# A change to a kernel

A Trainium2 kernel in Tile. Each change is traced through the code before it is run; then its result is given, and at the end why.

## The inputs

From the reference program:

~~~python
D_MODEL = 2048
BATCH = 1
SEQ = 256
DEPTH = 2
GRID_W = 64
CTX_LEN = 256
N_MIXERS = 4
ROPE_BASE = 10000.0
EPS = 1e-6
NEG_INF = -1e30
BLOCK = 128
HEAD_DIM = 128
SWA_HEADS = D_MODEL // HEAD_DIM
SWA_KV_HEADS = SWA_HEADS // 4
SWA_WINDOW = BLOCK
SWA_WIDTH = SWA_HEADS * HEAD_DIM
SWA_IN = SWA_WIDTH + 2 * SWA_KV_HEADS * HEAD_DIM + SWA_WIDTH
MLA_HEADS = D_MODEL // HEAD_DIM
MLA_Q_RANK = 512
MLA_KV_RANK = 256
MLA_NOPE = 128
MLA_ROPE = 64
MLA_V = 128
MLA_WIDTH = MLA_HEADS * MLA_V
MLA_IN = MLA_Q_RANK + MLA_KV_RANK + MLA_ROPE + MLA_WIDTH
HYENA_WIDTH = D_MODEL
HYENA_ORDER = 2
HYENA_BANDS = 16
HYENA_EMB = 1 + 2 * HYENA_BANDS
HYENA_HIDDEN = 64
HYENA_CONV = 3
HYENA_DECAY_TARGET = 1e-2
HYENA_FAST_DECAY = 0.3
HYENA_SLOW_DECAY = 1.5
HYENA_IN = (HYENA_ORDER + 1) * HYENA_WIDTH + HYENA_WIDTH
DIFF_HEADS = D_MODEL // (2 * HEAD_DIM)
DIFF_WIDTH = DIFF_HEADS * 2 * HEAD_DIM
DIFF_IN = 4 * DIFF_WIDTH
~~~

The reference program's inputs, by name, type and shape:

~~~text
x: float32 [1, 256, 2048]
c: float32 [1, 2048]
ctx: float32 [1, 256, 2048]
c_ctx: float32 [2048]
norm_g: float32 [2, 2048]
ada_w: float32 [2, 2048, 6144]
ada_b: float32 [2, 6144]
swa_w_in: float32 [1, 2048, 5120]
swa_q_g: float32 [1, 128]
swa_k_g: float32 [1, 128]
swa_sink: float32 [1, 16]
swa_w_out: float32 [1, 2048, 2048]
mla_w_in: float32 [1, 2048, 2880]
mla_qa_g: float32 [1, 512]
mla_kva_g: float32 [1, 256]
mla_w_qb: float32 [1, 512, 3072]
mla_w_kvb: float32 [1, 256, 4096]
mla_qn_nope_g: float32 [1, 128]
mla_qn_pe_g: float32 [1, 64]
mla_kn_nope_g: float32 [1, 128]
mla_kn_pe_g: float32 [1, 64]
mla_w_out: float32 [1, 2048, 2048]
hyena_w_in: float32 [0, 2048, 8192]
hyena_conv_w: float32 [0, 3, 6144]
hyena_conv_b: float32 [0, 6144]
hyena_f_w1: float32 [0, 33, 64]
hyena_f_b1: float32 [0, 64]
hyena_f_w2: float32 [0, 64, 64]
hyena_f_b2: float32 [0, 64]
hyena_f_freq: float32 [0, 2, 64]
hyena_f_w3: float32 [0, 64, 8192]
hyena_skip: float32 [0, 2, 2048]
hyena_w_out: float32 [0, 2048, 2048]
diff_w_in: float32 [0, 2048, 8192]
diff_q_g: float32 [0, 128]
diff_k_g: float32 [0, 128]
diff_lq1: float32 [0, 128]
diff_lk1: float32 [0, 128]
diff_lq2: float32 [0, 128]
diff_lk2: float32 [0, 128]
diff_subln_g: float32 [0, 256]
diff_w_out: float32 [0, 2048, 2048]
~~~

## The kernel

This version passes the check below. Parts that the changes do not touch are left out, as marked.

~~~python
# ... lines 1 to 3 stand in the diff
import concourse.bass as bass
import concourse.tile as tile
from concourse import mybir
from concourse.bass_utils import run_bass_kernel_spmd
from concourse._compat import with_exitstack
F32 = mybir.dt.float32
F32R = mybir.dt.float32r
BF16 = mybir.dt.bfloat16
AF = mybir.ActivationFunctionType
ALU = mybir.AluOpType
AX = mybir.AxisListType.X
PSUM = bass.MemoryType.PSUM
P = 128
KT = 16
D = 2048
NX = 256
# ... lines 20 to 25 left out
POOL = 0.0
# ... lines 27 to 34 left out
LAT_TQ = 2.061
FRAC = [0.32, 0.64, 0.82, 1.0]
G1, G1CUT = 0.9, 29
XONLY = 9
WB = 3
# ... lines 40 to 45 stand in the diff
def _win_pieces():
    out = []
    for k0, nk in GROUPS:
        for c in range(6):
            for u in range(0, nk, 2):
                out.append((k0 + u, min(2, nk - u), c))
# ... lines 52 to 74 stand in the diff
    def small(n, tag):
        return sp.tile([P, n], F32, tag=tag, name=nm(tag), bufs=6)
    def mmps():
        return pm.tile([P, 512], F32, tag="mm", name=nm("mm"))
    def tpps():
        return ps_.tile([P, 512], F32, tag="s", name=nm("tp"))
    def sps():
        return ps_.tile([P, 512], F32, tag="s", name=nm("s"))
    def htile(dt=F32R):
        return hp.tile([P, 512], dt, tag="h", name=nm("h"))
    def atile(dt=F32):
        return ap_.tile([P, 512], dt, tag="acc", name=nm("acc"))
    def ktile(dt=F32R):
        return bp.tile([P, 512], dt, tag="k", name=nm("k"))
    def qtile(dt=F32R):
        return bp.tile([P, 512], dt, tag="q", name=nm("q"), bufs=4)
    def ntile(dt=F32):
        return sp.tile([P, 256], dt, tag="kn", name=nm("kn"), bufs=3)
    def f(t):
        return t.bitcast(F32)
    def split(src, hi, lo):
        S.copy(hi, src)
        V.tensor_tensor(lo, src, f(hi), op=ALU.subtract)
    clock = [0.0]
    pend = []
    queue = []
# ... lines 101 to 116 stand in the diff
    def defer(us, fn, key=None):
        pend.append((clock[0] + us, fn, key))
    def run_due():
        while True:
            due = [e for e in pend if e[0] <= clock[0]]
# ... lines 122 to 124 left out
            pend.remove(e)
            e[1]()
    def ensure(key):
        for e in [x for x in pend if x[2] == key]:
            if e in pend:
                pend.remove(e)
                e[1]()
    def flush():
        while pend:
            e = min(pend, key=lambda x: x[0])
            pend.remove(e)
            e[1]()
    def piece(src, n, gen, split_it=True, key=None):
        queue.append(dict(src=src, n=n, gen=gen, split=split_it, key=key))
    def call(fn, key=None):
        queue.append(dict(src=None, gen=fn, key=key))
    def ahead():
        i = head[0]
        wk = {"w": AHEAD_DMA if i >= FIRST else -1, "k": AHEAD_K}
        n = {"w": 0, "k": 0}
        for j in range(i, min(len(queue), i + 40)):
            t = queue[j]
            if t["src"] is None:
                continue
            kind = t.get("kind", "w")
            if "raw" not in t and n[kind] <= wk[kind]:
                if kind == "w":
# ... lines 152 to 158 stand in the diff
            t = queue[j]
            if t["src"] is None or not t["split"]:
                continue
            if n > AHEAD_SPLIT or "raw" not in t:
                break
            if "w" not in t:
                c = t["n"]
                hi = wp.tile([P, 1024], F32R, tag="whi", name=nm("whi"), bufs=2)
                lo = wp.tile([P, 1024], F32R, tag="wlo", name=nm("wlo"), bufs=2)
                S.copy(hi[:, :c], t["raw"][:, :c])
                cut = c - int(c * t.get("pool", POOL)) // 64 * 64
                if cut:
                    V.tensor_tensor(lo[:, :cut], t["raw"][:, :cut], f(hi[:, :cut]), op=ALU.subtract)
                if cut < c:
                    G.tensor_tensor(lo[:, cut:c], t["raw"][:, cut:c], f(hi[:, cut:c]),
                                    op=ALU.subtract)
                t["w"] = (hi, lo)
            n += 1
    def step():
        if cur[0] is None:
            if head[0] >= len(queue):
                return False
            t = queue[head[0]]
            if t.get("wait") and t["wait"] not in done:
# ... lines 183 to 190 left out
            args = t["w"] if t["split"] else (t["raw"],)
# ... lines 192 to 212 left out
    def until(key):
        while key not in done:
            run_due()
            if not step():
                if not pend:
                    raise AssertionError(key)
                e = min(pend, key=lambda x: x[0])
                pend.remove(e)
                e[1]()
    def rsq(dst, src, n, eps):
        V.tensor_scalar(dst, src, eps, None, ALU.add)
        G.tensor_tensor(dst, dst, mhalf[:, :n], op=ALU.pow)
    mhalf = cp.tile([P, 16], F32, tag="mhalf", name="mhalf")
    V.memset(mhalf, -0.5)
    ones = cp.tile([P, P], F32, tag="ones", name="ones")
    V.memset(ones, 1.0)
    cc = const("cc", [P, 2, KT])
    ident = const("ident", [P, P])
    sil = cp.tile([P, KT, 32], F32, tag="sil", name="sil")
    V.memset(sil, 0.0)
    ce = tmp()[:, :2 * KT]
    cev = ce.rearrange("p (v k) -> p v k", v=2)
    S.activation(cev, cc, AF.Exp, scale=-1.0)
    V.tensor_scalar(ce, ce, 1.0, None, ALU.add)
    V.reciprocal(ce, ce)
    V.tensor_tensor(sil[:, :, 0:2], cc.rearrange("p v k -> p k v"),
                    cev.rearrange("p v k -> p k v"), op=ALU.mult)
    xk = {}
# ... lines 241 to 247 stand in the diff
            sq = tmp()
            S.activation(sq, t, AF.Square)
            V.tensor_tensor(ssq[kt % 2], ssq[kt % 2], sq, op=ALU.add)
    V.tensor_tensor(ssq[0], ssq[0], ssq[1], op=ALU.add)
    adab = const("adab", [P, 2, 48])
    normg = const("normg", [P, 2, KT])
    ada = [cp.tile([P, 2, 48], F32, tag=f"ada{i}", name=f"ada{i}") for i in range(2)]
    def ada_finish(ps, layer, cols, m, then):
        sb = tmp()
        V.tensor_copy(sb[:, :m * P], ps[:, :m * P])
        def later():
            tp = tpps()
            if len(cols) == 2:
                for i in range(2):
                    mm(tp[:, :64], sb[:, :P], ident[:, 64 * i:64 * (i + 1)], i == 0, i == 1)
# ... lines 263 to 266 left out
            for j, cs in enumerate(cols):
                i = 0
                while i < len(cs):
                    e = i + 1
                    while e < len(cs) and cs[e] == cs[e - 1] + 1:
                        e += 1
                    c0, n = cs[i], e - i
                    V.tensor_tensor(ada[layer][:, :, c0:c0 + n], tpv[:, 32 * j:32 * j + 2, i:e],
                                    adab[:, layer, c0:c0 + n].unsqueeze(1).to_broadcast([P, 2, n]),
                                    op=ALU.add)
                    i = e
            then()
        return later
    def ada_g(layer, k0, b):
        sl = slice(16 + k0, 16 + k0 + b)
        V.scalar_tensor_tensor(ada[layer][:, :, sl], ada[layer][:, :, sl], 1.0,
# ... lines 283 to 291 stand in the diff
        n = m * P
        off = sum(P * KT * 2 * x[1] * P for x in BATCHES[:bi])
        box = {}
        out = []
        def gen(q):
            def g(w):
                if q == 0:
                    box["ps"] = sps()
                    box["w"] = []
                r = 512 // n
                half = 4 // ng
# ... lines 303 to 311 stand in the diff
        for q in range(npc):
            src = a["ada0"][off + q * P * 512:off + (q + 1) * P * 512].rearrange("(p n) -> p n", p=P)
            out.append(dict(src=src, n=512, gen=gen(q), split=False, key=None, kind="k"))
        def fin():
            cols = []
            for j in range(ng):
                cols.append([k0 + nt if nt < b else 16 + k0 + nt - b
                             for nt in range(j * m, (j + 1) * m)])
            defer(LAT_ADA, ada_finish(box["ps"], 0, cols, m, lambda: ada_g(0, k0, b)), ("ada0", bi))
        out.append(dict(src=None, gen=fin, key=None))
        return out
    def ada_rest_tasks(sec, hf):
        box = {}
        out = []
        def gen(ck):
# ... lines 327 to 334 stand in the diff
            out.append(dict(src=a["ada1"][sec, hf, ck], n=1024, gen=gen(ck), split=False, key=None))
        def fin():
            cols = [[16 * sec + 8 * hf + 2 * j + i for i in range(2)] for j in range(4)]
            then = (lambda: ada_g(1, 8 * hf, 8)) if sec == 1 else (lambda: None)
            defer(LAT_ADA, ada_finish(box["ps"], 1, cols, 2, then), ("ada1", sec))
        out.append(dict(src=None, gen=fin, key=None))
        return out
    gv = {}
    def gate_prepare(layer, nv, alloc):
        gv[layer] = dict(cb=[])
        def one(i):
            def g():
                if i == 0:
                    gv[layer]["acc"] = ntile()[:, :64 * nv].rearrange("p (v n q) -> p v n q", v=nv, n=KT)
# ... lines 349 to 355 stand in the diff
                gv[layer]["cb"].append(t)
            return dict(src=None, gen=g, key=None)
        return [one(i) for i in range(4 * nv)]
    def gate0_tile(i):
# ... lines 360 to 362 left out
        return sp.tile([P, 512], F32, tag=tag, name=nm("cb"), bufs=3 if tag == "p" else 2)
    def gate_ada_tasks(layer, nv):
        out = []
        def gen(n, hf):
            def g(w):
                for q in range(2):
                    for v in range(nv):
# ... lines 370 to 373 left out
                        V.scalar_tensor_tensor(jk, w[:, sl], 0.5, cb, op0=ALU.mult, op1=ALU.mult,
                                               accum_out=gv[layer]["acc"][:, v, n, c0:c0 + 1])
# ... lines 376 to 378 left out
        for n in range(KT):
            for hf in range(2):
                out.append(dict(src=a["adag"][layer, n, hf], n=1024, gen=gen(n, hf), split=False,
# ... lines 382 to 385 left out
                V.tensor_reduce(d[:, v], gv[layer]["acc"][:, v], axis=AX, op=ALU.add)
            V.tensor_tensor(d, d, adab[:, layer, 32:48].unsqueeze(1).to_broadcast([P, nv, KT]),
                            op=ALU.add)
        out.append(dict(src=None, gen=fin, key=("adag", layer)))
# ... lines 390 to 425 left out
        S.activation(dst_hi, t, AF.Identity, bias=ad[:, v, kt:kt + 1])
        V.scalar_tensor_tensor(dst_lo, t, ad[:, v, kt:kt + 1], f(dst_hi),
                               op0=ALU.add, op1=ALU.subtract)
    box = {}
    h = {}
    def make_h0(kt):
        hi, lo = htile(), htile()
        for v in range(2):
            vs = slice(v * NX, (v + 1) * NX)
            norm_mod(hi[:, vs], lo[:, vs], xk[kt][:, vs], box["rb"][:, vs], 0, v, kt)
        h[kt] = (hi, lo)
    acc = {}
    cps = {}
    def qkv_piece(gi, k0, nk, kt0, n, c):
        def g(wh, wl):
            if kt0 == k0:
                cps[c] = [mmps() for _ in range(4)]
# ... lines 443 to 452 left out
    def qkv_evac(gi, c):
        def g():
            for t in range(4):
                if gi == 0:
                    acc[c, t] = atile()
                    S.copy(acc[c, t], cps[c][t])
# ... lines 459 to 466 stand in the diff
            if gi == len(GROUPS) - 1 and 2 <= c:
                swa_q(0, c - 2)
        return g
    def force(bi):
        return dict(src=None, gen=lambda: ensure(("ada0", bi)), key=None)
    gb = cp.tile([P, 384], F32, tag="gb", name="gb")
    gcol = cp.tile([P, 4], F32, tag="gcol", name="gcol")
    sinkb = cp.tile([P, HQ], F32, tag="sinkb", name="sinkb")
    nsink = cp.tile([P, HQ], F32, tag="nsink", name="nsink")
    masks = cp.tile([P, 3, P], BF16, tag="masks", name="masks")
    def rope_table(name, src, g, dim):
        qr = dim // 4
        t = cp.tile([P, 2, 2, dim], F32, tag=name, name=name)
        V.tensor_tensor(t[:, 0], src[:, 0], g.unsqueeze(1).to_broadcast([P, 2, dim]), op=ALU.mult)
# ... lines 481 to 483 left out
            dv = t[:, 1, tt].rearrange("p (b t) -> p b t", b=2)
            V.tensor_tensor(dv[:, :, :qr], sv[:, :, :qr], gv[:, :, qr:], op=ALU.mult)
            V.tensor_tensor(dv[:, :, qr:], sv[:, :, qr:], gv[:, :, :qr], op=ALU.mult)
        return t
# ... lines 488 to 499 stand in the diff
        tabs["k2"] = rope_table("rk_t2", rope2, gb[:, 320:384], 64)
    def rope(dst, scr, src, tab, tt, nh, dim):
        qr = dim // 4
        n = nh * dim
        V.tensor_tensor(dst[:, :n].rearrange("p (h d) -> p h d", h=nh),
                        src.rearrange("p (h d) -> p h d", h=nh),
                        tab[:, 0, tt].unsqueeze(1).to_broadcast([P, nh, dim]), op=ALU.mult)
        s4 = src.rearrange("p (h b t) -> p h b t", h=nh, b=2)
        d4 = scr[:, :n].rearrange("p (h b t) -> p h b t", h=nh, b=2)
        t4 = tab[:, 1, tt].rearrange("p (b t) -> p b t", b=2).unsqueeze(1).to_broadcast([P, nh, 2, 2 * qr])
        V.tensor_tensor(d4[:, :, :, :qr], s4[:, :, :, qr:], t4[:, :, :, :qr], op=ALU.mult)
        V.tensor_tensor(d4[:, :, :, qr:], s4[:, :, :, :qr], t4[:, :, :, qr:], op=ALU.mult)
        V.tensor_tensor(dst[:, :n], dst[:, :n], scr[:, :n], op=ALU.add)
    def sumsq(src, nh, dim, dst, scale):
        scr = tmp()
        for j in range(nh):
            S.activation(scr[:, :dim], src[:, j * dim:(j + 1) * dim], AF.Square, scale=scale,
                         accum_out=dst[:, j:j + 1])
    def pv_t(pa, nk):
        out = []
        for kp in range(nk // 2):
# ... lines 521 to 525 left out
            ph = sp.tile([P, 512], F32R, tag="pth", name=nm("pth"), bufs=2)
            pl = sp.tile([P, 512], F32R, tag="ptl", name=nm("ptl"), bufs=2)
            split(tp, ph, pl)
            out.append((ph, pl))
        return out
    def pv_m(pts, vs, ops):
        nk = 2 * len(pts)
        for kp, (ph, pl) in enumerate(pts):
            for u in range(2):
                kk = 2 * kp + u
                vh, vl = vs(kk)
                sl = slice(u * 256, (u + 1) * 256)
                mm3(ops, vh, vl, ph[:, sl], pl[:, sl], kk == 0, kk == nk - 1)
# ... lines 539 to 545 stand in the diff
        if g % 2 == 0:
            for t in range(4):
                kvacc[t] = acc[0, t] if g == 0 else reload(3, t)
        gs = slice((g % 2) * P, (g % 2 + 1) * P)
        gv = slice(256 + (g % 2) * P, 256 + (g % 2 + 1) * P)
# ... lines 551 to 566 left out
        for t in range(4):
            ts_ = slice(t * P, (t + 1) * P)
            split(kvacc[t][:, gv], vh[:, ts_], vl[:, ts_])
        def later():
# ... lines 571 to 574 left out
            split(tp, kh, kl)
        defer(LAT_PREP, later, ("kv", g))
        kT[g] = (kh, kl)
        vt[g] = (vh, vl)
    def swa_q(p, t):
        g, pr = divmod(p, 2)
        cs = slice(pr * 256, (pr + 1) * 256)
        if g == 0:
# ... lines 583 to 589 stand in the diff
        V.tensor_scalar(rq, ss[:, :2], float(P), EPS * P, ALU.mult, ALU.add)
        G.tensor_tensor(rq, rq, mhalf[:, :2], op=ALU.pow)
        if t < 2:
            src = tmp()
            rope(src, src[:, 256:], q, tabs["q"], t, 2, P)
# ... lines 595 to 597 left out
        def later():
# ... lines 599 to 602 left out
            if t < 2:
                split(tp, qh, ql)
            else:
                S.activation(qh, tp, AF.Copy, scale=gcol[:, 0:1])
# ... lines 607 to 609 left out
    def swa_unit(p, t):
        g, pr = divmod(p, 2)
# ... lines 612 to 656 left out
    def gate_tasks(wsrc, hd, n, dst):
        box = {}
        out = []
        def gen(hf):
            def g(wh, wl):
                if hf == 0:
                    box["ps"] = mmps()
                ps = box["ps"]
                for u in range(8):
                    kt = hf * 8 + u
                    us = slice(u * P, (u + 1) * P)
# ... lines 668 to 679 left out
        out.append(dict(src=None, gen=fin, key=("gate", n, hd)))
# ... lines 681 to 686 left out
    first = ada_first_tasks(0)
# ... lines 688 to 697 left out
    for gi, (k0, nk) in enumerate(GROUPS):
        main = []
        for c in range(6):
            while pi < len(wins) and wins[pi][2] == c and k0 <= wins[pi][0] < k0 + nk:
                kt0, n, _ = wins[pi]
# ... lines 703 to 734 left out
    x1, x1d = {}, {}
    ssq1 = {}
    h1 = [{}, {}]
    def o0_split(v, hd):
        if v == 0:
            o0[hd] = (htile(), htile())
        vs = slice(v * NX, (v + 1) * NX)
        split(sg[hd][:, vs], o0[hd][0][:, vs], o0[hd][1][:, vs])
    def out0_tasks(v0, v1, n, cuts=(0, 8, 16)):
        box = {}
        out = []
        vs = slice(v0 * NX, (v1 + 1) * NX)
        def gen(ka, kb):
            def g(wh, wl):
                if ka == 0:
                    box["ps"] = mmps()
                for kt in range(ka, kb):
                    us = slice((kt - ka) * P, (kt - ka + 1) * P)
                    oh, ol = o0[kt]
                    mm3(box["ps"][:, vs], wh[:, us], wl[:, us], oh[:, vs], ol[:, vs],
                        kt == 0, kt == KT - 1)
# ... lines 756 to 758 left out
        for ka, kb in zip(cuts, cuts[1:]):
            hf, u = divmod(ka, 8)
            out.append(dict(src=a["wout"][n, hf][:, u * P:(u + kb - ka) * P], n=(kb - ka) * P,
                            gen=gen(ka, kb), split=True, key=None, wt=WB if v0 < v1 else 1))
        def fin():
            if v0 == 0:
                x1[n] = atile()
            for v in range(v0, v1 + 1):
                fin_half(n, v, box["ps"][:, v * NX:(v + 1) * NX])
        out.append(dict(src=None, gen=fin, key=("x1", v0, v1, n), wt=0))
        return out
# ... lines 770 to 781 stand in the diff
        else:
            t = tmp()[:, :NX]
            S.activation(t, x1[n][:, vs], AF.Square)
            V.tensor_tensor(ssq1[v][:, :NX], ssq1[v][:, :NX], t, op=ALU.add)
        if n == (KT - 1 if v == 0 or XONLY == 0 else XONLY - 1):
            def mk(rb):
                box["rb", v] = rb
                if v == 1:
                    for kt in range(KT):
                        norm1(1, kt)
            defer(2.0, lambda: rms_bcast(ssq1[v], 2, mk, 3.0), ("h1", v))
    def norm1(v, kt):
        vs = slice(v * NX, (v + 1) * NX)
        hi, lo = [t[:, vs] for t in o0[kt]]
        norm_mod(hi, lo, x1[kt][:, vs], box["rb", v][:, :NX], 1, v, kt)
        h1[v][kt] = (hi, lo)
    out0 = [dict(src=None, gen=lambda: None, key=None, wait="o0a")]
# ... lines 799 to 801 left out
    out0.append(dict(src=None, gen=lambda: None, key=None, wait="o0b"))
# ... lines 803 to 808 left out
    out0.append(dict(src=None, gen=lambda: None, key=None, wait="o0c"))
# ... lines 810 to 821 left out
    for p in range(8):
        for hd in (2 * p, 2 * p + 1):
            until(("gate", NT, hd))
        if p == 7:
            for hd in range(12):
                o0_split(0, hd)
            done.add("o0a")
        t_start = clock[0]
        for t in range(4):
# ... lines 831 to 833 left out
            if p == 7 and t == 2:
                ensure(("t", 7, 1))
                pump(clock[0] + 3.0)
# ... lines 837 to 839 left out
                done.add("o0b")
# ... lines 841 to 846 left out
    flush()
    for hd in range(16):
        o0_split(1, hd)
    done.add("o0c")
# ... lines 851 to 857 stand in the diff
    def mwy_piece(pr):
        def g(wh, wl):
            if pr == 0:
                box["y"] = [mmps() for _ in range(2)]
            for t in range(2):
                for u in range(2):
# ... lines 864 to 867 left out
                    mm3(box["y"][t], hh[:, ts_], hl[:, ts_], wh[:, ws], wl[:, ws],
                        kt == 0, kt == KT - 1)
                    yield
        return g
    def mwx_piece(pr):
        def g(wh, wl):
            if pr == 0:
                box["x"] = [sps() for _ in range(2)] + [mmps() for _ in range(2)]
            for t in range(4):
                for u in range(2):
# ... lines 878 to 881 left out
                    mm3(box["x"][t][:, :320], hh[:, ts_], hl[:, ts_], wh[:, ws], wl[:, ws],
# ... lines 883 to 904 left out
    def lat_x():
# ... lines 906 to 908 left out
        for t in range(4):
# ... lines 910 to 915 left out
            ck = tmp()
# ... lines 917 to 1049 left out
    def mla_unit(p, j):
# ... lines 1051 to 1067 left out
        def vs(kk):
# ... lines 1069 to 1094 left out
    for p in range(8):
# ... lines 1096 to 1104 left out
        kvt = dict(src=a["wkvb"][p], n=1024, gen=kv_task(p), split=True, key=None)
        if p > 1:
            kvt["wait"] = ("adone", p - 2)
        dq.append(kvt)
        if p < 7:
            dq += mla_gate_tasks(p + 1, 0)
        dq.append(dict(src=None, gen=lambda: None, key=("kvq", p)))
    dq += mla_gate_tasks(7, 1)
    queue.extend(dq)
    def out1_tasks(n, cuts=(0, 8, 16)):
        box = {}
        out = []
        def gen(ka, kb):
            def g(wh, wl):
                if ka == 0:
                    box["ps"] = mmps()
                for kt in range(ka, kb):
                    us = slice((kt - ka) * P, (kt - ka + 1) * P)
                    mm3(box["ps"][:, :NX], wh[:, us], wl[:, us], *o1[kt], kt == 0, kt == KT - 1)
                    if kt % 2 == 1:
                        yield
            return g
        for ka, kb in zip(cuts, cuts[1:]):
            hf, u = divmod(ka, 8)
            out.append(dict(src=a["mwo"][n, hf][:, u * P:(u + kb - ka) * P], n=(kb - ka) * P,
# ... lines 1130 to 1140 stand in the diff
    early = [out1_tasks(n, (0, 8, 12, 16)) for n in range(EARLY1)]
    for t in early:
        queue.extend(t[:2])
    queue.append(dict(src=None, gen=lambda: None, key=None, wait="o1"))
    for t in early:
        queue.extend(t[2:])
    for n in range(EARLY1, KT):
        queue.extend(out1_tasks(n))
    def o1_split(p):
        for j in range(2):
            o1[2 * p + j] = halves.pop(0), halves.pop(0)
            split(sg1[p][:, j, :], *o1[2 * p + j])
    ensure(("h1", 0))
    until(("kvq", 0))
    for p in range(8):
        until(("kvq", p))
        until(("gate", NX, 2 * p))
# ... lines 1158 to 1161 left out
        if p == 7:
            until(("gate", NX, 15))
# ... lines 1164 to 1166 left out
            done.add("o1a")
        for j in range(2):
            t_start = clock[0]
            mla_unit(p, j)
            if p < 7 or j == 0:
                pump(t_start + (PER_M if p < 7 else PER_ML))
    flush()
    for p in range(6, 8):
        o1_split(p)
# ... lines 1176 to 1181 stand in the diff
    row = np.repeat(np.arange(rows, dtype=np.float32), 64)
    col = np.tile(np.arange(64, dtype=np.float32), rows)
    half = dim // 2
    inv = (1.0 / (np.float32(10000.0) ** (np.arange(0, half, 2, dtype=np.float32) / np.float32(half)))).astype(np.float32)
    ar = row[:, None] * inv[None, :]
    ac = col[:, None] * inv[None, :]
    ang = np.concatenate([ar, ar, ac, ac], axis=-1).astype(np.float32)
    cos, sin = np.cos(ang), np.sin(ang)
    qr = half // 2
    sgn = np.ones(dim, np.float32)
    sgn[:qr] = -1
    sgn[half:half + qr] = -1
    t = np.stack([cos, sin * sgn]).astype(np.float32)
    return np.ascontiguousarray(t.reshape(2, 2, P, dim).transpose(2, 0, 1, 3))
def _cols(v):
    return np.asarray(v).reshape(-1, P).T
def _layout(i):
    C = np.ascontiguousarray
    o = {}
    o["cc"] = C(np.stack([_cols(i["c"][0]), _cols(i["c_ctx"])], 1))
    o["ident"] = np.eye(P, dtype=np.float32)
    o["adab"] = C(np.stack([_cols(i["ada_b"][0]), _cols(i["ada_b"][1])], 1))
    o["normg"] = C(np.stack([_cols(i["norm_g"][0]), _cols(i["norm_g"][1])], 1))
    xT = np.concatenate([i["x"][0].T, i["ctx"][0].T], 1)
    o["xT"] = C(xT.reshape(KT, P, NT).transpose(1, 0, 2))
    aw = i["ada_w"][0].reshape(KT, P, 48, P)
    parts = []
    for k0, b in BATCHES:
        m, ng, _, npc = _ada_shape(b)
# ... lines 1211 to 1241 left out
    o["wkvb"] = C(kb.reshape(2, P, 8, 512).transpose(2, 1, 0, 3).reshape(8, P, 1024))
    def bc(*vs):
        return C(np.broadcast_to(np.concatenate(vs)[None], (P, sum(len(v) for v in vs))))
    o["gb"] = bc(i["swa_q_g"][0], i["swa_k_g"][0], i["mla_qn_pe_g"][0], i["mla_kn_pe_g"][0])
    o["gb2"] = bc(i["mla_qa_g"][0], i["mla_kva_g"][0], i["mla_qn_nope_g"][0], i["mla_kn_nope_g"][0])
    o["gcol"] = C(np.stack([i["swa_q_g"][0], i["swa_k_g"][0], i["mla_qn_nope_g"][0],
                            i["mla_kn_nope_g"][0]], 1))
    o["sinkb"] = bc(i["swa_sink"][0])
    o["rope1"] = _tables(128)
    o["rope2"] = _tables(64)
    import ml_dtypes
    qi = np.arange(P)[:, None]
    ki = np.arange(P)[None, :]
    neg = np.float32(-1e30)
    mk = np.stack([np.where(ki <= qi, np.float32(0), neg), np.where(ki >= qi, np.float32(0), neg),
                   np.eye(P, dtype=np.float32)], 1)
    o["masks"] = C(mk.astype(ml_dtypes.bfloat16))
    return o
def kernel(**inputs):
    used = ("x", "c", "ctx", "c_ctx", "norm_g", "ada_w", "ada_b", "swa_w_in", "swa_q_g", "swa_k_g",
            "swa_sink", "swa_w_out", "mla_w_in", "mla_qa_g", "mla_kva_g", "mla_w_qb", "mla_w_kvb",
            "mla_qn_nope_g", "mla_qn_pe_g", "mla_kn_nope_g", "mla_kn_pe_g", "mla_w_out")
    arrays = _layout({k: np.asarray(inputs[k]) for k in used})
    nc = bacc.Bacc("TRN2", target_bir_lowering=False, num_devices=1)
    aps = {n: nc.dram_tensor(n, v.shape, mybir.dt.from_np(v.dtype), kind="ExternalInput").ap()
# ... lines 1267 to 1273 stand in the diff
    res = run_bass_kernel_spmd(nc, [arrays], core_ids=[0])
    outT = np.asarray(res.results[0]["out"])
    return np.ascontiguousarray(outT.reshape(D, NX).T)[None]
~~~

## The check

Each version is built for the chip and then run in the instruction-level simulator with its race detector on. The run must end, and the outputs must be finite and agree with the reference within bounds. A version can fail by a data race, a semaphore race, a deadlock, NaN or inf, wrong values, a read of memory that it has not written, or a refusal by the build. The simulator fills memory that was never written with NaN and refuses most reads of bytes that still belong to an earlier tile. Tile gives a tile its slot at its first write; tiles of one tag take their slots in the order in which the code first writes them, while other ready work may be reordered; a deadlock over slots is found when the kernel is built.

## Change 1, to the kernel above

~~~diff
--- before.py
+++ after.py
@@ -1,3 +1,4 @@
+import heapq
 import numpy as np
 from contextlib import ExitStack
 import concourse.bacc as bacc
@@ -40,6 +41,326 @@
 NORM0, NORM1 = 0, 0.95
 LAT_PREP, LAT_T, LAT_M, LAT_KV, LAT_Q = 11.613, 7.0, 3.5, 12.878, 11.691
 PAIR, PAIR_LAST, PER_M, PER_ML = 36.4, 23.522, 15.054, 13.26
+class View:
+    __slots__ = ("t", "ops", "idx", "parts", "dtype")
+    def __init__(self, t, ops, idx, parts, dtype):
+        self.t, self.ops, self.idx, self.parts, self.dtype = t, ops, idx, parts, dtype
+    @property
+    def shape(self):
+        return (self.parts,) + self.idx.shape
+    def _with(self, op, idx, parts=None, dtype=None):
+        return View(self.t, self.ops + (op,), idx, parts or self.parts, dtype or self.dtype)
+    def __getitem__(self, key):
+        key = key if isinstance(key, tuple) else (key,)
+        lo, hi, _ = key[0].indices(self.parts)
+        return self._with(("get", key), self.idx[key[1:]], hi - lo)
+    def rearrange(self, pattern, **sizes):
+        left, right = [_axes(x) for x in pattern.split("->")]
+        assert left[0] == ["p"] and right[0] == ["p"]
+        dims = []
+        for n, group in zip(self.idx.shape, left[1:]):
+            known = 1
+            for x in group:
+                known *= sizes.get(x, 1)
+            for x in group:
+                dims.append((x, sizes.get(x, n // known)))
+        names = [x for x, _ in dims]
+        order = [names.index(x) for group in right[1:] for x in group]
+        idx = self.idx.reshape([n for _, n in dims]).transpose(order)
+        size = dict(dims)
+        shape = [int(np.prod([size[x] for x in group])) for group in right[1:]]
+        return self._with(("re", pattern, sizes), idx.reshape(shape))
+    def unsqueeze(self, d):
+        return self._with(("un", d), np.expand_dims(self.idx, d - 1))
+    def to_broadcast(self, shape):
+        return self._with(("bc", list(shape)), np.broadcast_to(self.idx, shape[1:]))
+    def bitcast(self, dt):
+        return self._with(("bit", dt), self.idx, dtype=dt)
+    def mask(self):
+        m = 0
+        for b in np.unique(self.idx.ravel() >> 5):
+            m |= 1 << int(b)
+        return m
+    def real(self):
+        x = self.t.real
+        for op in self.ops:
+            if op[0] == "get":
+                x = x[op[1]]
+            elif op[0] == "re":
+                x = x.rearrange(op[1], **op[2])
+            elif op[0] == "un":
+                x = x.unsqueeze(op[1])
+            elif op[0] == "bc":
+                x = x.to_broadcast(op[1])
+            else:
+                x = x.bitcast(op[1])
+        return x
+def _axes(text):
+    out, inside = [], None
+    for w in text.replace("(", " ( ").replace(")", " ) ").split():
+        if w == "(":
+            inside = []
+        elif w == ")":
+            out.append(inside)
+            inside = None
+        elif inside is not None:
+            inside.append(w)
+        else:
+            out.append([w])
+    return out
+class ToBe:
+    def __init__(self, pool, shape, dt, tag, bufs, name, space):
+        self.pool, self.shape, self.dt, self.tag = pool, shape, dt, tag
+        self.bufs, self.name, self.space = bufs, name, space
+        self.real = None
+        self.writes, self.reads = [], []
+        self.users = 0
+        self.slot = None
+        self.done = 0.0
+class Node:
+    __slots__ = ("eng", "emit", "occ", "lat", "key", "n", "deps", "outs", "left", "ready", "start",
+                 "end", "news", "tiles", "alt", "need", "order")
+    def __init__(self, eng, emit, occ, lat, key, n):
+        self.eng, self.emit, self.occ, self.lat, self.key, self.n = eng, emit, occ, lat, key, n
+        self.deps, self.order, self.outs, self.news = [], [], [], []
+        self.ready, self.start, self.end, self.alt = 0.0, None, None, None
+SEM = 40.0
+DMA_LAT, DMA_RATE = 2000.0, 320.0
+class Plan:
+    def __init__(self, tc):
+        self.tc, self.nc = tc, tc.nc
+        self.nodes, self.tags = [], {}
+        self.clock, self.lead_us = [0.0], 0.0
+    def pool(self, real, bufs, space="SB"):
+        plan = self
+        class Pool:
+            def tile(_, shape, dt, tag=None, name=None, bufs_=None, bufs=bufs):
+                t = ToBe(real, list(shape), dt, tag, bufs, name, space)
+                plan.tags.setdefault((space, tag), []).append(t)
+                idx = np.arange(int(np.prod(shape[1:]))).reshape(shape[1:])
+                return View(t, (), idx, shape[0], dt)
+        return Pool()
+    def dram(self, shape, dt, name):
+        t = ToBe(None, list(shape), dt, None, 0, name, bass.MemoryType.DRAM)
+        return View(t, (), np.arange(int(np.prod(shape[1:]))).reshape(shape[1:]), shape[0], dt)
+    def lead(self, us):
+        plan = self
+        class Lead:
+            def __enter__(_):
+                _.was, plan.lead_us = plan.lead_us, us
+            def __exit__(_, *x):
+                plan.lead_us = _.was
+        return Lead()
+    def engine(self, name):
+        plan = self
+        real = {"PE": self.nc.tensor, "DVE": self.nc.vector, "ACT": self.nc.scalar,
+                "POOL": self.nc.gpsimd, "SP": self.nc.sync}[name]
+        class Engine:
+            def __getattr__(_, op):
+                def call(*args, **kw):
+                    plan.add(name, real, op, args, kw)
+                return call
+        return Engine()
+    def add(self, eng, real, op, args, kw):
+        outs = [args[0]] + ([kw["accum_out"]] if "accum_out" in kw else [])
+        ins = [x for x in args[1:] if isinstance(x, View)]
+        ins += [v for k, v in kw.items() if isinstance(v, View) and k != "accum_out"]
+        if op == "dma_start":
+            outs = [x for x in outs if isinstance(x, View)]
+        occ, lat = self.cost(eng, op, args, kw, ins)
+        def emit():
+            r = [x.real() if isinstance(x, View) else x for x in args]
+            k = {n: x.real() if isinstance(x, View) else x for n, x in kw.items()}
+            getattr(real, op)(*r, **k)
+        self.node(eng, emit, occ, lat, outs, ins)
+    def group(self, eng, calls, occ, lat):
+        real = {"PE": self.nc.tensor}[eng]
+        outs, ins = [], []
+        for op, args, kw in calls:
+            outs.append(args[0])
+            ins += [x for x in list(args[1:]) + list(kw.values()) if isinstance(x, View)]
+        def emit():
+            for op, args, kw in calls:
+                getattr(real, op)(*[x.real() if isinstance(x, View) else x for x in args],
+                                  **{n: x.real() if isinstance(x, View) else x for n, x in kw.items()})
+        self.node(eng, emit, occ, lat, outs, ins)
+    def node(self, eng, emit, occ, lat, outs, ins):
+        v = Node(eng, emit, occ, lat, self.clock[0] - self.lead_us, len(self.nodes))
+        deps, order = set(), set()
+        tiles = {}
+        for x in ins:
+            tiles.setdefault(id(x.t), [x.t, 0, 0])[1] |= x.mask()
+        for x in outs:
+            tiles.setdefault(id(x.t), [x.t, 0, 0])[2] |= x.mask()
+        for t, r, w in tiles.values():
+            for m, e in t.writes:
+                if m & (r | w):
+                    (order if e.eng == eng == "PE" else deps).add(e.n)
+            if w:
+                for m, e in t.reads:
+                    if m & w:
+                        (order if e.eng == eng else deps).add(e.n)
+                t.writes = [(m & ~w, e) for m, e in t.writes if m & ~w]
+                t.reads = [(m & ~w, e) for m, e in t.reads if m & ~w]
+                t.writes.append((w, v))
+            if r:
+                t.reads.append((r, v))
+            if w and t.space != bass.MemoryType.DRAM:
+                v.news.append(t)
+            t.users += 1
+        v.deps, v.order = sorted(deps - {v.n}), sorted(order - deps - {v.n})
+        v.tiles = [t for t, _, _ in tiles.values()]
+        self.nodes.append(v)
+    def cost(self, eng, op, args, kw, ins):
+        n = 1
+        for d in args[0].shape[1:]:
+            n *= d
+        for x in ins:
+            n = max(n, int(np.prod(x.shape[1:]))) if eng != "PE" else n
+        psum = any(isinstance(x, View) and x.t.space == bass.MemoryType.PSUM for x in list(args) + ins)
+        if eng == "PE":
+            if op == "transpose":
+                return 109.0, 275.0
+            f32 = args[1].dtype == F32 if len(args) > 1 else kw["lhsT"].dtype == F32
+            occ = 4 * n / 2.4 + 200 if f32 else max(54.0, 0.428 * n + 8)
+            return occ, occ + 165
+        if eng == "DVE":
+            d = n / 0.96 + 150
+            if op == "tensor_scalar" and not psum:
+                d = n / 1.92 + 160
+            if op in ("memset",):
+                d = n / 0.96 + 60
+            if op == "reciprocal":
+                d = 8 * n / 0.96 + 150
+            if any(int(np.prod(x.shape[1:])) == 1 for x in ins) and n > 1:
+                d += 60
+            return d - 65 + (80 if "accum_out" in kw else 0) * 0, d + (80 if "accum_out" in kw else 0)
+        if eng == "ACT":
+            d = 165 + 0.833 * n + 60 * sum(int(np.prod(x.shape[1:])) == 1 for x in ins[1:])
+            if "accum_out" in kw:
+                d += 193
+            return d - 50, d
+        if eng == "POOL":
+            return (700.0, 720.0) if n < 3 else (1010.0, 1030.0)
+        b = 4 * n * args[0].shape[0]
+        return 60.0, b
+    def settle(self):
+        nodes = self.nodes
+        users = {}
+        for v in nodes:
+            v.outs = []
+            for t in v.tiles:
+                users[id(t)] = users.get(id(t), 0) + 1
+        for v in nodes:
+            v.left = len(v.deps) + len(v.order)
+            for d in v.deps:
+                nodes[d].outs.append((v, True))
+            for d in v.order:
+                nodes[d].outs.append((v, False))
+        engines = ("PE", "DVE", "ACT", "POOL", "SP")
+        free = dict.fromkeys(engines, 0.0)
+        pipe = [0.0]
+        waiting = {e: [] for e in engines}
+        able = {e: [] for e in engines}
+        parked = {}
+        head = dict.fromkeys(self.tags, 0)
+        slots = {}
+        for tag, tiles in self.tags.items():
+            slots[tag] = [(0.0, i, None) for i in range(max(t.bufs for t in tiles))]
+        left = users
+        def offer(v):
+            for t in v.news:
+                if t.slot is None:
+                    parked.setdefault(id(t), []).append(v)
+                    return
+            heapq.heappush(waiting[v.eng], (max([v.ready] + [t.slot for t in v.news]), v.n, v))
+        def give(tag):
+            tiles = self.tags[tag]
+            while head[tag] < len(tiles) and slots[tag]:
+                t = tiles[head[tag]]
+                head[tag] += 1
+                if not t.users:
+                    continue
+                s = min(slots[tag], key=lambda s: (s[2] not in (None, t.dt), s[0], s[1]))
+                slots[tag].remove(s)
+                t.slot, t.place = s[:2]
+                for v in parked.pop(id(t), ()):
+                    offer(v)
+        for tag in self.tags:
+            give(tag)
+        for v in nodes:
+            if not v.left:
+                offer(v)
+        out = []
+        while len(out) < len(nodes):
+            best = None
+            for e in engines:
+                if able[e]:
+                    at = free[e]
+                elif waiting[e]:
+                    at = max(free[e], waiting[e][0][0])
+                else:
+                    continue
+                if best is None or at < best[0]:
+                    best = (at, e)
+            if best is None:
+                stuck = [v for v in nodes if v.start is None][:6]
+                raise AssertionError(("stuck", len(out), [(v.n, v.eng, v.left, [(t.name, t.slot) for t in v.news]) for v in stuck]))
+            at, e = best
+            while waiting[e] and waiting[e][0][0] <= at:
+                _, _, v = heapq.heappop(waiting[e])
+                heapq.heappush(able[e], (v.key, v.n, v))
+            _, _, v = heapq.heappop(able[e])
+            v.start = at
+            free[e] = at + v.occ
+            if e == "SP":
+                begin = max(at + v.occ, pipe[0])
+                pipe[0] = begin + v.lat / DMA_RATE
+                v.end = pipe[0] + DMA_LAT
+            else:
+                v.end = at + v.lat
+            out.append(v)
+            for w, full in v.outs:
+                if full:
+                    w.ready = max(w.ready, v.end + (SEM if w.eng != e else 25.0))
+                else:
+                    w.ready = max(w.ready, at + v.occ)
+                w.left -= 1
+                if not w.left:
+                    offer(w)
+            for t in v.tiles:
+                t.done = max(t.done, v.end if e != "PE" else at + v.occ + 120)
+                left[id(t)] -= 1
+                if not left[id(t)] and t.space != bass.MemoryType.DRAM:
+                    tag = (t.space, t.tag)
+                    slots[tag].append((t.done + SEM, t.place, t.dt))
+                    give(tag)
+        return sorted(out, key=lambda v: (v.start, v.n))
+    def emit(self):
+        order = self.settle()
+        homes = {}
+        size = {tag: max(int(np.prod(t.shape[1:])) for t in ts) for tag, ts in self.tags.items()}
+        for v in order:
+            for t in v.tiles:
+                if t.real is None:
+                    if t.space == bass.MemoryType.DRAM:
+                        t.real = self.tc.dram_tile(t.shape, t.dt, name=t.name)
+                        continue
+                    tag = (t.space, t.tag)
+                    own = t.bufs == 1
+                    had = homes.get((tag, t.place))
+                    if had is None or had[0] != t.dt:
+                        had = homes[tag, t.place] = t.dt, t.pool.tile(
+                            t.shape if own else [P, size[tag]], t.dt,
+                            tag=f"{t.tag}_{t.place}", name=f"{t.name}_{t.place}", bufs=1)
+                    x = had[1]
+                    if not own:
+                        x = x[:, :int(np.prod(t.shape[1:]))]
+                        if len(t.shape) == 3:
+                            x = x.rearrange("p (a b) -> p a b", b=t.shape[2])
+                    t.real = x
+            v.emit()
+        return order
 def _ada_shape(b):
     m = -(-2 * b // 4)
     return m, 2 * b // m, 2 * b * P, KT * 2 * b * P // 512
@@ -52,23 +373,23 @@
     return out
 @with_exitstack
 def tile_hybrid_two_layer(ctx: ExitStack, tc: tile.TileContext, a: dict):
-    nc = tc.nc
-    PE, V, S, G = nc.tensor, nc.vector, nc.scalar, nc.gpsimd
-    cp = ctx.enter_context(tc.tile_pool(name="cp", bufs=1))
-    hp = ctx.enter_context(tc.tile_pool(name="hp", bufs=32))
-    ap_ = ctx.enter_context(tc.tile_pool(name="accp", bufs=24))
-    bp = ctx.enter_context(tc.tile_pool(name="bp", bufs=8))
-    wp = ctx.enter_context(tc.tile_pool(name="wp", bufs=4))
-    sp = ctx.enter_context(tc.tile_pool(name="sp", bufs=2))
-    pm = ctx.enter_context(tc.tile_pool(name="pm", bufs=4, space=PSUM))
-    ps_ = ctx.enter_context(tc.tile_pool(name="psp", bufs=4, space=PSUM))
+    plan = Plan(tc)
+    PE, V, S, G, SP = [plan.engine(x) for x in ("PE", "DVE", "ACT", "POOL", "SP")]
+    cp = plan.pool(ctx.enter_context(tc.tile_pool(name="cp", bufs=1)), 1)
+    hp = plan.pool(ctx.enter_context(tc.tile_pool(name="hp", bufs=32)), 32)
+    ap_ = plan.pool(ctx.enter_context(tc.tile_pool(name="accp", bufs=24)), 24)
+    bp = plan.pool(ctx.enter_context(tc.tile_pool(name="bp", bufs=8)), 8)
+    wp = plan.pool(ctx.enter_context(tc.tile_pool(name="wp", bufs=4)), 4)
+    sp = plan.pool(ctx.enter_context(tc.tile_pool(name="sp", bufs=2)), 2)
+    pm = plan.pool(ctx.enter_context(tc.tile_pool(name="pm", bufs=4, space=PSUM)), 4, bass.MemoryType.PSUM)
+    ps_ = plan.pool(ctx.enter_context(tc.tile_pool(name="psp", bufs=4, space=PSUM)), 4, bass.MemoryType.PSUM)
     uid = [0]
     def nm(s):
         uid[0] += 1
         return f"{s}{uid[0]}"
     def const(name, shape, dt=F32):
         t = cp.tile(shape, dt, tag=name, name=name)
-        nc.sync.dma_start(t, a[name])
+        SP.dma_start(t, a[name])
         return t
     def tmp():
         return sp.tile([P, 512], F32, tag="t2k", name=nm("t"), bufs=4)
@@ -101,16 +422,33 @@
     head = [0]
     done = set()
     cur = [None]
-    def mm(ps, l, r, start, stop, **k):
-        PE.matmul(ps, lhsT=l, rhs=r, start=start, stop=stop, **k)
+    plan.clock = clock
+    run = []
+    class together:
+        def __init__(self, extra=0.0):
+            self.extra = extra
+        def __enter__(self):
+            run.append([])
+        def __exit__(self, *x):
+            calls = run.pop()
+            occ = self.extra + sum(c[3] for c in calls)
+            plan.group("PE", [c[:3] for c in calls], occ, occ + 165.0)
+    def mm(ps, l, r, start, stop, share=1, **k):
         n = 1
         for d in r.shape[1:]:
             n *= d
-        clock[0] += (n / 2400.0 + 0.003) * (4 if l.dtype == F32 else 1)
+        occ = (4 * n / 2.4 / share + 10 if l.dtype == F32 else max(54.0, 0.428 * n + 10))
+        c = ("matmul", (ps,), dict(lhsT=l, rhs=r, start=start, stop=stop, **k), occ)
+        if run:
+            run[-1].append(c)
+        else:
+            plan.group("PE", [c[:3]], occ, occ + 165.0)
+        clock[0] += (n / 2400.0 + 0.003) * (4 if l.dtype == F32 else 1) / share
     def mm3(ps, lh, ll, rh, rl, first, last):
-        mm(ps, lh, rh, first, False)
-        mm(ps, lh, rl, False, False)
-        mm(ps, ll, rh, False, last)
+        with together():
+            mm(ps, lh, rh, first, False)
+            mm(ps, lh, rl, False, False)
+            mm(ps, ll, rh, False, last)
     def tr(dst, src):
         PE.transpose(dst, src, ident)
         clock[0] += 0.109
@@ -152,7 +490,7 @@
                     t["raw"] = wp.tile([P, 1024], F32, tag="raw", name=nm("raw"))
                 else:
                     t["raw"] = ktile(F32)
-                nc.sync.dma_start(t["raw"][:, :t["n"]], t["src"])
+                SP.dma_start(t["raw"][:, :t["n"]], t["src"])
             n[kind] += 1
         n = 0
         for j in range(i, min(len(queue), i + 40)):
@@ -241,7 +579,7 @@
     ssq = [qtile(F32) for _ in range(2)]
     for kt in range(KT):
         t = xk[kt] = htile(F32) if kt < KT - 1 else qtile(F32)
-        nc.sync.dma_start(t, a["xT"][:, kt, :])
+        SP.dma_start(t, a["xT"][:, kt, :])
         if kt < 2:
             S.activation(ssq[kt], t, AF.Square)
         else:
@@ -283,9 +621,8 @@
                                normg[:, layer, k0:k0 + b].unsqueeze(1).to_broadcast([P, 2, b]),
                                op0=ALU.add, op1=ALU.mult)
     def mm_ada(ps, ck, j, w, n, half=1):
-        mm(ps[32 * j:32 * j + 32, :n], sil[:, ck, :], w, ck < half, ck >= KT - half,
+        mm(ps[32 * j:32 * j + 32, :n], sil[:, ck, :], w, ck < half, ck >= KT - half, 4,
            tile_position=(0, 32 * j))
-        clock[0] -= 0.75 * (n / 600.0)
     def ada_first_tasks(bi):
         k0, b = BATCHES[bi]
         m, ng, per_ck, npc = _ada_shape(b)
@@ -303,9 +640,10 @@
                 box["w"] += [(q * r + u, w[:, u * n:(u + 1) * n]) for u in range(r)]
                 if len(box["w"]) < 4:
                     return
-                for i, wu in box["w"]:
-                    ck, j = divmod(i, ng)
-                    mm_ada(box["ps"], ck, j + ng * (ck % half), wu, n, half)
+                with together(330.0):
+                    for i, wu in box["w"]:
+                        ck, j = divmod(i, ng)
+                        mm_ada(box["ps"], ck, j + ng * (ck % half), wu, n, half)
                 box["w"] = []
                 yield
             return g
@@ -327,8 +665,9 @@
             def g(w):
                 if ck == 0:
                     box["ps"] = mmps()
-                for j in range(4):
-                    mm_ada(box["ps"], ck, j, w[:, j * 256:(j + 1) * 256], 256)
+                with together(330.0):
+                    for j in range(4):
+                        mm_ada(box["ps"], ck, j, w[:, j * 256:(j + 1) * 256], 256)
                 yield
             return g
         for ck in range(KT):
@@ -349,7 +688,7 @@
                 t = alloc(i)
                 if layer == 0:
                     G.tensor_copy(t[:, :1], f(h[2][1][:, :1]))
-                nc.sync.dma_start(t, a["crow"][i].partition_broadcast(P))
+                SP.dma_start(t, a["crow"][i].partition_broadcast(P))
                 th = tmp()
                 S.activation(th, t, AF.Tanh, scale=0.5)
                 V.scalar_tensor_tensor(t, th, 1.0, t, op0=ALU.add, op1=ALU.mult)
@@ -459,8 +798,8 @@
                 else:
                     V.tensor_tensor(acc[c, t], acc[c, t], cps[c][t], op=ALU.add)
                 if gi == len(GROUPS) - 1 and c >= 2:
-                    d = tc.dram_tile([P, 512], F32, name=nm("spill"))
-                    nc.sync.dma_start(d, acc[c, t])
+                    d = plan.dram([P, 512], F32, name=nm("spill"))
+                    SP.dma_start(d, acc[c, t])
                     acc[c, t] = d
             if gi == len(GROUPS) - 1 and c == 0:
                 swa_kv(0)
@@ -488,12 +827,12 @@
     tabs = {}
     def tables():
         for t, n in ((gb, "gb"), (gcol, "gcol"), (sinkb, "sinkb"), (masks, "masks")):
-            nc.sync.dma_start(t, a[n])
+            SP.dma_start(t, a[n])
         V.tensor_scalar(nsink, sinkb, -1.0, None, ALU.mult)
         rope1 = tmp().rearrange("p (a t d) -> p a t d", a=2, t=2)
-        nc.sync.dma_start(rope1, a["rope1"])
+        SP.dma_start(rope1, a["rope1"])
         rope2 = tmp()[:, :256].rearrange("p (a t d) -> p a t d", a=2, t=2)
-        nc.sync.dma_start(rope2, a["rope2"])
+        SP.dma_start(rope2, a["rope2"])
         tabs["q"] = rope_table("rq_t", rope1, gb[:, 0:128], 128)
         tabs["k"] = rope_table("rk_t", rope1, gb[:, 128:256], 128)
         tabs["q2"] = rope_table("rq_t2", rope2, gb[:, 256:320], 64)
@@ -539,7 +878,7 @@
     kT, vt, kvacc, qT, sg = {}, {}, {}, {}, {}
     def reload(c, t):
         t2 = atile()
-        nc.sync.dma_start(t2, acc[c, t])
+        SP.dma_start(t2, acc[c, t])
         return t2
     def swa_kv(g):
         kh, kl, vh, vl = ktile(), ktile(), ktile(), ktile()
@@ -583,7 +922,7 @@
             q = acc[1, t][:, cs]
         else:
             q = ntile()
-            nc.sync.dma_start(q, acc[(2, 4, 5)[g - 1], t][:, cs])
+            SP.dma_start(q, acc[(2, 4, 5)[g - 1], t][:, cs])
         ss = small(4, "ss")
         sumsq(q, 2, P, ss, P ** -0.5)
         rq = sp.tile([P, 2], F32, tag="rq", name=nm("rq"), bufs=6)
@@ -770,12 +1109,12 @@
     def fin_half(n, v, ps):
         vs = slice(v * NX, (v + 1) * NX)
         xres = tmp()[:, :NX]
-        nc.sync.dma_start(xres, a["xT"][:, n, vs])
+        SP.dma_start(xres, a["xT"][:, n, vs])
         V.scalar_tensor_tensor(x1[n][:, vs], ps, ada[0][:, v, 32 + n:33 + n],
                                xres, op0=ALU.mult, op1=ALU.add)
         if v == 0:
-            x1d[n] = tc.dram_tile([P, NX], F32, name=nm("x1d"))
-            nc.sync.dma_start(x1d[n], x1[n][:, vs])
+            x1d[n] = plan.dram([P, NX], F32, name=nm("x1d"))
+            SP.dma_start(x1d[n], x1[n][:, vs])
         if v not in ssq1:
             ssq1[v] = atile()
             S.activation(ssq1[v][:, :NX], x1[n][:, vs], AF.Square)
@@ -851,7 +1190,7 @@
     until("x1")
     gb2 = [atile() for _ in range(2)]
     for i in range(2):
-        nc.sync.dma_start(gb2[i], a["gb2"][:, i * 512:(i + 1) * 512])
+        SP.dma_start(gb2[i], a["gb2"][:, i * 512:(i + 1) * 512])
     lat = {}
     halves = [o0[kt][i][:, NX:] for kt in range(KT) for i in range(2)]
     halves_x = [o0[kt][i][:, :NX] for kt in range(KT) for i in range(2)]
@@ -1130,11 +1469,11 @@
                             gen=gen(ka, kb), split=True, key=None))
         def fin():
             xr = tmp()
-            nc.sync.dma_start(xr[:, :NX], x1d[n])
+            SP.dma_start(xr[:, :NX], x1d[n])
             y = tmp()
             V.scalar_tensor_tensor(y[:, :NX], box["ps"][:, :NX], ada[1][:, 0, 32 + n:33 + n],
                                    xr[:, :NX], op0=ALU.mult, op1=ALU.add)
-            nc.sync.dma_start(a["out"][n], y[:, :NX])
+            SP.dma_start(a["out"][n], y[:, :NX])
         out.append(dict(src=None, gen=fin, key=("out1", n)))
         return out
     queue.append(dict(src=None, gen=lambda: None, key=None, wait="o1a"))
@@ -1176,6 +1515,7 @@
     done.add("o1")
     until(("out1", KT - 1))
     flush()
+    return plan.emit()
 def _tables(dim):
     n = NX
     rows = n // 64
@@ -1267,7 +1607,7 @@
            for n, v in arrays.items()}
     aps["out"] = nc.dram_tensor("out", (KT, P, NX), F32, kind="ExternalOutput").ap()
     with tile.TileContext(nc, schedule_with_timeline_sim=True) as tc:
-        with tc.manual_schedule(engines={mybir.EngineType.PE}):
+        with tc.manual_schedule():
             tile_hybrid_two_layer(tc, aps)
     if not nc.is_finalized():
         nc.finalize()
~~~

### Trace

**1. Hunks in order.**
- `import heapq`.
- New `View`, `_axes`, `ToBe`, `Node` and `Plan`. Calls are recorded, a list schedule is simulated, and the real calls are emitted in start order.
- Pools become `plan.pool(...)`, with counts unchanged: cp 1, h 32, acc 24, k 8, wp 4, sp 2, PSUM 4+4. `nc.sync` becomes `SP`.
- `mm` goes through `plan.group`, and `mm3` makes one node of three matmuls.
- `mm_ada` passes `share` 4 and drops its clock correction. The ada pieces are grouped in `together(330.0)`.
- Spill tiles come from `plan.dram`.
- `return plan.emit()` is added at the end of the kernel function.
- `tc.manual_schedule()` now covers every engine.

**2. Is the emission order a legal order of the data flow?** The list is `sorted(out, key=lambda v: (v.start, v.n))`. For a full edge, `w.ready = max(w.ready, v.end + ...)`. For an order edge, `w.ready = at + v.occ`. A matmul with N=512 has occ 0.428*512+10 = 229 ns, so its successor starts at least 229 ns later. The lowest occ is a DVE memset, n/0.96+60-65. With n=16 that is 11.7, but with n=1 it is -4. Order edges leave only from readers on the same engine, or from PE writers. A memset reads nothing, so no successor hangs on the negative number. It can only move `free` back by a few ns. A node popped as able at 100 could then start at 96, while its producer ended at least 25 ns before 100 and started a whole latency earlier. The producer still sorts first, so the order is topological.

**3. Does the block mask lose an edge?** `self.idx.ravel() >> 5` gives one bit per 32 elements, with partitions ignored. Take A writing element 0, B writing element 1, and C reading both. B meets A in `t.writes` and depends on it. `(m & ~w)` then drops A, and C depends on B. The path C-B-A remains. An in-place update such as `V.tensor_tensor(ssq[0], ssq[0], ssq[1])` clears old reads after adding edges from them, then files itself as writer and reader. Rope's second half-write falls in other blocks or gets an edge. Ignoring partitions only adds edges. `bitcast` keeps idx, and F32 and F32R elements have equal size. No edge is lost.

**4. PSUM accumulation.** An accumulating matmul is a writer, and PE against PE gives an order edge on shared blocks.
- `qkv_piece` on `cps[c][t]`, first trip start=True and last trip stop: same columns, so a chain.
- `out0_tasks`: `box["ps"][:, vs]` is one column range for all 16 kt, a chain.
- `mwx_piece`: four separate tiles, `[:, :320]` each.
- `mm_ada`: four partition quadrants have one mask, so they are chained and emitted together.

Could a start=True on other columns of the bank fall between two nodes of an open group? The Trainium skill's PSUM page says such a start clears the whole bank's bits on its quadrants, so the open group would then overwrite. `mm3` alone is atomic because `with together()` emits its three calls back to back. The printed kt loops have one group per tile. In `ada_finish`, both matmuls name `tp[:, :64]`. The score units and the else branch at 263-266 are left out. There, a follow-up whose operands are ready becomes able at exactly `at + v.occ`, and its smaller (key, n) wins over later groups. Nothing printed breaks this.

**5. Slots.** `give` hands slots out in creation order, and `slots[tag].append((t.done + SEM, t.place, t.dt))` returns one after the last user in the plan. For tag "raw" with 4 places, tiles 1-4 take places 0-3. Tile 5 takes whichever place comes back, and its DMA starts no earlier than `t.slot`, after every user of the old tile started. In `emit`, `homes[tag, t.place]` reuses the same real tile if the dtype matches, so old and new owner share one handle. Tile then sees ordinary WAR and WAW, and it generates the semaphores. PE adds `at + v.occ + 120` to `done`, which is only an estimate; real waits do not rest on it.

**6. Dtype change on a place.** An "h" place goes from F32 (`xk`) to F32R (`hi`). A new tile under tag `h_3`, bufs=1, replaces the home. All accesses of the old handle were emitted before, since the new owner starts after them. Going back to F32 makes a third tile, not a revived first handle. No access to a released tile follows.

**7. Can slots deadlock?** Within the real build, each tag has one buffer and every previous owner's accesses precede the new first write, in one topological list with each engine in list order. No cycle is possible. Inside `settle`, creation order is tighter than first-write order. `kh, kl, vh, vl = ktile()...` takes four of 8 "k" places although kh and kl are written in the deferred `later`. Two groups fill 8, and ada pieces use the same tag. A cycle would raise `("stuck", ...)`. `users` counts skip unused tiles. Whether the third group is created before the first one's readers depends on left-out lines in `swa_unit` and the driver, so this stays open without evidence of a fault.

**8. View arithmetic.** `ce.rearrange("p (v k) -> p v k", v=2)`: n=32, v=2, k=16. "p v k -> p k v" transposes to (16,2), matching `sil[:, :, 0:2]`. `tab[:, 0, tt].unsqueeze(1).to_broadcast([P, nh, dim])`: (dim) to (1,dim) to (nh,dim). `ps[32*j:32*j+32, :n]`: `key[0].indices(128)` gives 32 parts, and `real()` replays the same keys. Every printed partition key is a slice. `ada` has bufs 1, so `own` keeps its shape [P,2,48]. Tiles with more bufs are 2-D [P, size[tag]] and are sliced, with a rearrange for 3-D.

**9. Keyword and DRAM operands.** `accum_out` joins outs, and a `bias` or `scale` View joins ins. A DRAM AP is not a View: `a["out"][n]` is filtered from outs, yet `cost` reads only its `.shape`. For `SP.dma_start(d, acc[c, t])`, d is a View, so its reload via `acc[c,t][:, cs]` gets a full edge. `t.real = self.tc.dram_tile(...)` is created at that first write, and Tile tracks the later read. The skill's DMA page warns that two DMAs on one queue are not ordered; here the wait Tile makes from the shared dram tile orders them.

**10. Space and names.** Sizes are max elements per tag times the same count of places, as before. PSUM stays 4+4 banks. (space, tag) keys merge SB pools, but the printed tags do not collide. `uid` keeps names distinct. The class-body default `bufs=bufs` resolves to the enclosing argument.

**11. Clock change.** Old per `mm_ada`: n/600+0.012-0.75n/600 = n/2400+0.012. New: n/2400+0.003. It moves deferral points and the nodes' keys `self.clock[0] - self.lead_us`. `until` still drains `pend` when the queue stalls.

**12. Weighing.** No printed line gives a certain fault. The riskiest new access is the first write of a logical tile into a home still read by the previous owner. It is closed by `slots[tag].append((t.done + SEM, ...))` for order and by the shared real tile for the wait. What remains is a stuck plan over creation-order slots, then an accumulation group reordered across columns of a bank in left-out lines. A pass is forecast.

Verdict before the run: it passes the check (chance of passing: 70 in 100).

### Result

The version passed the check.

## Why change 1 passed

A near version deadlocked:

~~~text
DeadlockException: Deadlock detected!
Tile k943_7_2182 (needed by I-2183, InstTensorTensor from kernel.py::174) is waiting for a slot of tag 'k_7' of pool 'bp' (bufs=1); all of that tag's slots are held by k45_7_141.
If the tiles on a line above must be live at the same time, raise bufs= for their tag or give some of them another tag.
  line 1610, in kernel: with tile.TileContext(nc, schedule_with_timeline_sim=True) as tc:
~~~

From that version to this one:

~~~diff
--- before.py
+++ after.py
@@ -206,5 +206,5 @@
             if r:
                 t.reads.append((r, v))
-            if not t.users and t.space != bass.MemoryType.DRAM:
+            if w and t.space != bass.MemoryType.DRAM:
                 v.news.append(t)
             t.users += 1
@@ -272,5 +272,5 @@
             for t in v.news:
                 if t.slot is None:
-                    parked[id(t)] = v
+                    parked.setdefault(id(t), []).append(v)
                     return
             heapq.heappush(waiting[v.eng], (max([v.ready] + [t.slot for t in v.news]), v.n, v))
@@ -285,6 +285,5 @@
                 slots[tag].remove(s)
                 t.slot, t.place = s[:2]
-                v = parked.pop(id(t), None)
-                if v is not None:
+                for v in parked.pop(id(t), ()):
                     offer(v)
         for tag in self.tags:
~~~

The plan is most fragile where several instructions write separate parts of one tile with no edge between them. An example is the four `split(kvacc[t][:, gv], vh[:, ts_], vl[:, ts_])` writes. `if w and t.space != bass.MemoryType.DRAM: v.news.append(t)` gives every writer the slot condition. `offer` parks a writer while `t.slot is None`, and otherwise counts `t.slot` in its earliest time. Readers follow writers by edges. `parked.setdefault(id(t), []).append(v)` with `for v in parked.pop(id(t), ())` keeps and wakes all parked writers. A slot comes back only after the old tile's last user is scheduled, so each place has one owner at a time in emission order.

In the near version `not t.users` bound only the first node that used a tile. A later independent writer could be listed before the slot was free. Its message fits: `k943_7` is wanted by an `InstTensorTensor` while `k45_7` holds `k_7` with `bufs=1`. `emit` asks for a second tile on a place only when `had[0] != t.dt`, so the home's dtype differed, and accesses of `k45_7` still followed in the order. Which write it was is not printed; a `split` subtract is likely. The deciding rule comes from this code and the message: with each engine in list order, emit all accesses of the old tile before any first write of the new one; an old access left behind that write in its engine's order, or depending on it, deadlocks the build.

The trace in hindsight. The forecast was right. Steps 5 and 6 decided it, and their claim that the new owner starts after all accesses of the old one holds. Both took it from the slot's return time alone. Neither quoted the `if w` line in `node` nor the parked list, nor asked about a second independent writer, which is where the near version broke. The real risk was therefore closed only in part. 

Step 4's part about the score units and step 7's third group rested on left-out lines. The result settles step 7's stuck plan and shows no accumulation fault in the simulator. It settles nothing about the chip. The second fault named in step 12, a reordered accumulation group, did not show in this version's run.

To carry over. When a hand-written scheduler assigns tile slots, check that every writer of a tile waits for its slot, not only the first recorded one, and that all writers parked on one tile are kept and woken.
